# Middle stage: moving the latent-output copies between engines, a shorter softmax-maximum chain, and a new spacing of the projection fill parts

A Trainium2 kernel in raw Bass, reviewed for correctness before it was run.

## The reference

~~~python
import math
import jax, jax.numpy as jnp
from jax import lax
import numpy as np
D_MODEL = 2048
BATCH = 1
SEQ = 512
DEPTH = 1
DEC_BATCH = 8
DEC_SEQ = 8
PAST_LEN = 2048
PAGE_SIZE = 128
N_HEADS = 8
QK_NOPE_DIM = 128
QK_ROPE_DIM = 64
V_HEAD_DIM = 128
Q_RANK = 512
KV_RANK = 256
MLA_WIDTH = N_HEADS * V_HEAD_DIM
MLA_SCALE = (QK_NOPE_DIM + QK_ROPE_DIM) ** -0.5
ROPE_THETA = 10000.0
Q_BLOCK = 128
POOL_GROUPS = 4
POOL_WINDOWS = (2, 4, 8, 16)
POOL_GROUP_DIM = 128
POOL_WIDTH = POOL_GROUPS * POOL_GROUP_DIM
POOL_STATE_LEN = 15
MEM_TOKENS = 256
MEM_HEADS = 4
MEM_HEAD_DIM = 128
MEM_WIDTH = MEM_HEADS * MEM_HEAD_DIM
D_MIX = MLA_WIDTH + POOL_WIDTH + MEM_WIDTH
D_IN = Q_RANK + KV_RANK + QK_ROPE_DIM + POOL_WIDTH + MEM_WIDTH + D_MIX
SPLIT_POINTS = (Q_RANK, Q_RANK + KV_RANK, Q_RANK + KV_RANK + QK_ROPE_DIM,
                Q_RANK + KV_RANK + QK_ROPE_DIM + POOL_WIDTH,
                Q_RANK + KV_RANK + QK_ROPE_DIM + POOL_WIDTH + MEM_WIDTH)
RMS_EPS = 1e-6
kernel_name = "hymba_mla_pool_memory_decode_step"
def rms_norm(x, g):
    xf = x.astype(jnp.float32)
    y = xf * lax.rsqrt(jnp.mean(xf * xf, axis=-1, keepdims=True) + RMS_EPS)
    return (y * g.astype(jnp.float32)).astype(x.dtype)
def rope_tables(pos):
    inv = ROPE_THETA ** (-jnp.arange(0, QK_ROPE_DIM, 2, dtype=jnp.float32) / QK_ROPE_DIM)
    ang = pos.astype(jnp.float32)[:, None] * inv[None, :]
    return jnp.cos(ang), jnp.sin(ang)
def apply_rope(x, cos, sin):
    x1, x2 = jnp.split(x.astype(jnp.float32), 2, axis=-1)
    return jnp.concatenate([x1 * cos - x2 * sin, x1 * sin + x2 * cos], axis=-1).astype(x.dtype)
def project(x, pos, attn_norm, w_in, q_a_norm, w_q_b, kv_a_norm, w_k_b):
    h = rms_norm(x, attn_norm)
    z = jnp.einsum('btd,de->bte', h, w_in)
    q_a, ckv, krope, u, qm, gate = jnp.split(z, SPLIT_POINTS, axis=-1)
    q = jnp.einsum('btr,rhe->bthe', rms_norm(q_a, q_a_norm), w_q_b)
    q_nope, q_rope = q[..., :QK_NOPE_DIM], q[..., QK_NOPE_DIM:]
    cos, sin = rope_tables(pos)
    q_rope = apply_rope(q_rope, cos[:, None, :], sin[:, None, :]) * MLA_SCALE
    krope = apply_rope(krope, cos, sin)
    ckv = rms_norm(ckv, kv_a_norm)
    q_lat = jnp.einsum('bthe,rhe->bthr', q_nope, w_k_b) * MLA_SCALE
    return q_lat, q_rope, ckv, krope, u, qm, gate
def mla_attend(q_lat, q_rope, ckv, krope, mask):
    s = (jnp.einsum('bthr,bsr->bhts', q_lat, ckv)
         + jnp.einsum('bthe,bse->bhts', q_rope, krope)).astype(jnp.float32)
    s = jnp.where(mask[None, None], s, -jnp.inf)
    p = jax.nn.softmax(s, axis=-1).astype(ckv.dtype)
    return jnp.einsum('bhts,bsr->bthr', p, ckv)
def prompt_mla(q_lat, q_rope, ckv, krope):
    b, t = q_lat.shape[0], q_lat.shape[1]
    key_pos = jnp.arange(t)
    def block(i):
        start = i * Q_BLOCK
        ql = lax.dynamic_slice_in_dim(q_lat, start, Q_BLOCK, axis=1)
        qr = lax.dynamic_slice_in_dim(q_rope, start, Q_BLOCK, axis=1)
        qpos = start + jnp.arange(Q_BLOCK)
        mask = key_pos[None, :] <= qpos[:, None]
        return mla_attend(ql, qr, ckv, krope, mask)
    o = lax.map(block, jnp.arange(t // Q_BLOCK))
    return jnp.moveaxis(o, 0, 1).reshape(b, t, N_HEADS, KV_RANK)
def sample_mla(q_lat, q_rope, ckv_new, krope_new, cache_ckv, cache_krope, page_table, layer):
    key_pos = jnp.arange(PAST_LEN + DEC_SEQ)
    q_pos = PAST_LEN + jnp.arange(DEC_SEQ)
    mask = key_pos[None, :] <= q_pos[:, None]
    def one_seq(args):
        ql, qr, ck_new, kr_new, pages = args
        ck = jnp.concatenate([cache_ckv[layer, pages].reshape(-1, KV_RANK).astype(ck_new.dtype), ck_new], axis=0)
        kr = jnp.concatenate([cache_krope[layer, pages].reshape(-1, QK_ROPE_DIM).astype(kr_new.dtype), kr_new], axis=0)
        return mla_attend(ql[None], qr[None], ck[None], kr[None], mask)[0]
    return lax.map(one_seq, (q_lat, q_rope, ckv_new, krope_new, page_table))
def pool_mix(u_ext, n_new, w_pool, pool_scale):
    b, length, _ = u_ext.shape
    uf = u_ext.astype(jnp.float32).reshape(b, length, POOL_GROUPS, POOL_GROUP_DIM)
    cs = jnp.concatenate([jnp.zeros_like(uf[:, :1]), jnp.cumsum(uf, axis=1)], axis=1)
    rows = jnp.arange(length - n_new, length)
    hi = cs[:, rows + 1]
    means = []
    for g, w in enumerate(POOL_WINDOWS):
        lo = jnp.maximum(rows + 1 - w, 0)
        cnt = (rows + 1 - lo).astype(jnp.float32)[None, :, None]
        means.append((hi[:, :, g] - cs[:, lo, g]) / cnt)
    diff = (jnp.stack(means, axis=2) - uf[:, length - n_new:]).astype(u_ext.dtype)
    y = jnp.einsum('btgc,gcd->btgd', diff, w_pool).reshape(b, n_new, POOL_WIDTH)
    return y * pool_scale
def mem_kv(mem, mem_norm, w_mem_kv):
    kv = jnp.einsum('bmd,de->bme', rms_norm(mem, mem_norm), w_mem_kv)
    k, v = jnp.split(kv, 2, axis=-1)
    b, m = mem.shape[0], mem.shape[1]
    return (k.reshape(b, m, MEM_HEADS, MEM_HEAD_DIM), v.reshape(b, m, MEM_HEADS, MEM_HEAD_DIM))
def cross_attend(qm, k, v):
    b, t = qm.shape[0], qm.shape[1]
    q = qm.reshape(b, t, MEM_HEADS, MEM_HEAD_DIM) * (MEM_HEAD_DIM ** -0.5)
    s = jnp.einsum('bthd,bmhd->bhtm', q, k.astype(q.dtype)).astype(jnp.float32)
    p = jax.nn.softmax(s, axis=-1).astype(q.dtype)
    return jnp.einsum('bhtm,bmhd->bthd', p, v.astype(q.dtype)).reshape(b, t, MEM_WIDTH)
def combine(x, o_lat, pool_out, cross_out, gate, w_v_b, w_out):
    b, t = x.shape[0], x.shape[1]
    mla_out = jnp.einsum('bthr,rhd->bthd', o_lat, w_v_b).reshape(b, t, MLA_WIDTH)
    mix = jnp.concatenate([mla_out, pool_out, cross_out], axis=-1) * jax.nn.silu(gate)
    return x + jnp.einsum('bte,ed->btd', mix, w_out)
def setup_inputs(seed: int = 0) -> dict:
    key = jax.random.key(seed)
    ks = jax.random.split(key, 24)
    n_pages = PAST_LEN // PAGE_SIZE
    n_used = DEC_BATCH * n_pages
    n_phys = (n_used * 5) // 4
    nrm = lambda k, shape, scale=1.0: jax.random.normal(k, shape, jnp.float32) * scale
    page_table = jax.random.permutation(ks[5], n_phys)[:n_used].reshape(DEC_BATCH, n_pages).astype(jnp.int32)
    return {
        "x_prompt": nrm(ks[0], (BATCH, SEQ, D_MODEL)),
        "x_sample": nrm(ks[1], (DEC_BATCH, DEC_SEQ, D_MODEL)),
        "mem_prompt": nrm(ks[2], (BATCH, MEM_TOKENS, D_MODEL)),
        "cache_ckv": nrm(ks[3], (DEPTH, n_phys, PAGE_SIZE, KV_RANK)),
        "cache_krope": nrm(ks[4], (DEPTH, n_phys, PAGE_SIZE, QK_ROPE_DIM)),
        "page_table": page_table,
        "state_pool": nrm(ks[6], (DEPTH, DEC_BATCH, POOL_STATE_LEN, POOL_WIDTH)),
        "cache_mem_k": nrm(ks[7], (DEPTH, DEC_BATCH, MEM_TOKENS, MEM_HEADS, MEM_HEAD_DIM)),
        "cache_mem_v": nrm(ks[8], (DEPTH, DEC_BATCH, MEM_TOKENS, MEM_HEADS, MEM_HEAD_DIM)),
        "attn_norm": 1.0 + nrm(ks[9], (DEPTH, D_MODEL), 0.05),
        "mem_norm": 1.0 + nrm(ks[10], (DEPTH, D_MODEL), 0.05),
        "w_in": nrm(ks[11], (DEPTH, D_MODEL, D_IN), D_MODEL ** -0.5),
        "q_a_norm": 1.0 + nrm(ks[12], (DEPTH, Q_RANK), 0.05),
        "w_q_b": nrm(ks[13], (DEPTH, Q_RANK, N_HEADS, QK_NOPE_DIM + QK_ROPE_DIM), Q_RANK ** -0.5),
        "kv_a_norm": 1.0 + nrm(ks[14], (DEPTH, KV_RANK), 0.05),
        "w_k_b": nrm(ks[15], (DEPTH, KV_RANK, N_HEADS, QK_NOPE_DIM), KV_RANK ** -0.5),
        "w_v_b": nrm(ks[16], (DEPTH, KV_RANK, N_HEADS, V_HEAD_DIM), KV_RANK ** -0.5),
        "w_pool": nrm(ks[17], (DEPTH, POOL_GROUPS, POOL_GROUP_DIM, POOL_GROUP_DIM), POOL_GROUP_DIM ** -0.5),
        "pool_scale": 1.0 + nrm(ks[18], (DEPTH, POOL_WIDTH), 0.05),
        "w_mem_kv": nrm(ks[19], (DEPTH, D_MODEL, 2 * MEM_WIDTH), D_MODEL ** -0.5),
        "w_out": nrm(ks[20], (DEPTH, D_MIX, D_MODEL), D_MIX ** -0.5),
        "final_norm": 1.0 + nrm(ks[21], (D_MODEL,), 0.05),
    }
def reference(x_prompt, x_sample, mem_prompt, cache_ckv, cache_krope, page_table, state_pool,
              cache_mem_k, cache_mem_v, attn_norm, mem_norm, w_in, q_a_norm, w_q_b, kv_a_norm,
              w_k_b, w_v_b, w_pool, pool_scale, w_mem_kv, w_out, final_norm):
    pos_p = jnp.arange(SEQ)
    pos_s = PAST_LEN + jnp.arange(DEC_SEQ)
    xp, xs = x_prompt, x_sample
    ckv_p, kr_p, pool_p, mk_p, mv_p, ckv_s, kr_s, pool_s = [], [], [], [], [], [], [], []
    for l in range(DEPTH):
        q_lat, q_rope, ckv, krope, u, qm, gate = project(
            xp, pos_p, attn_norm[l], w_in[l], q_a_norm[l], w_q_b[l], kv_a_norm[l], w_k_b[l])
        o_lat = prompt_mla(q_lat, q_rope, ckv, krope)
        pool_out = pool_mix(u, SEQ, w_pool[l], pool_scale[l])
        mk, mv = mem_kv(mem_prompt, mem_norm[l], w_mem_kv[l])
        cross = cross_attend(qm, mk, mv)
        xp = combine(xp, o_lat, pool_out, cross, gate, w_v_b[l], w_out[l])
        ckv_p.append(ckv)
        kr_p.append(krope)
        pool_p.append(u[:, SEQ - POOL_STATE_LEN:])
        mk_p.append(mk)
        mv_p.append(mv)
        q_lat, q_rope, ckv, krope, u, qm, gate = project(
            xs, pos_s, attn_norm[l], w_in[l], q_a_norm[l], w_q_b[l], kv_a_norm[l], w_k_b[l])
        o_lat = sample_mla(q_lat, q_rope, ckv, krope, cache_ckv, cache_krope, page_table, l)
        u_ext = jnp.concatenate([state_pool[l].astype(u.dtype), u], axis=1)
        pool_out = pool_mix(u_ext, DEC_SEQ, w_pool[l], pool_scale[l])
        cross = cross_attend(qm, cache_mem_k[l], cache_mem_v[l])
        xs = combine(xs, o_lat, pool_out, cross, gate, w_v_b[l], w_out[l])
        ckv_s.append(ckv)
        kr_s.append(krope)
        pool_s.append(u_ext[:, DEC_SEQ:])
    y_prompt = rms_norm(xp, final_norm)
    y_sample = rms_norm(xs, final_norm)
    return (y_prompt, y_sample, jnp.stack(ckv_p), jnp.stack(kr_p), jnp.stack(pool_p),
            jnp.stack(mk_p), jnp.stack(mv_p), jnp.stack(ckv_s), jnp.stack(kr_s), jnp.stack(pool_s))
_drawn_inputs = setup_inputs
def setup_inputs(seed=0):
    import zlib
    import numpy as np
    out = dict(_drawn_inputs(seed))
    spreads = {}
    factors = {'cache_ckv': 3.77,
     'cache_krope': 7.062,
     'q_a_norm': 8.0,
     'pool_scale': 4.781,
     'cache_mem_k': 5.128,
     'cache_mem_v': 4.191}
    for name, (base, spread) in spreads.items():
        noise = np.random.default_rng([zlib.crc32(name.encode()), seed]).standard_normal(out[name].shape)
        drawn = base * np.exp(spread * noise) if base else spread * noise
        out[name] = __import__('jax').numpy.asarray(drawn.astype(out[name].dtype))
    for name, factor in factors.items():
        out[name] = (out[name] * factor).astype(out[name].dtype)
    return out
~~~

## The kernel before

This version passed the check below.

Parts that the change does not touch are left out, as marked.

~~~python
import math
from contextlib import ExitStack
import numpy as np
import concourse.bass as bass
from concourse import mybir
F32 = mybir.dt.float32
F32R = mybir.dt.float32r
I32 = mybir.dt.int32
ALU = mybir.AluOpType
ACT = mybir.ActivationFunctionType
AX = mybir.AxisListType.X
P = 128
D = 2048
SEQ = 512
DB, DS = 8, 8
NS = DB * DS
T = SEQ + NS
TH = T // 2
TT = 5
KD = D // P
PAST, PAGE = 2048, 128
NPAGE = PAST // PAGE
NH, NOPE, ROPE, DV = 8, 128, 64, 128
QR, KVR = 512, 256
KV = KVR + ROPE
SCALE = (NOPE + ROPE) ** -0.5
GR, GW, STATE = 4, (2, 4, 8, 16), 15
MT, MH, MD = 256, 4, 128
MW = MH * MD
MSCALE = MD ** -0.5
EPS = 1e-6
MEM_UNITS = KD
KV_UNITS, KV_K = 6, 3
PGATE, GATE, QM = range(0, 4), range(5, 17), (4, 17, 18, 19)
FEATS, FRONT = 20, 5
BASE = KV_UNITS + MEM_UNITS
UNITS = BASE + 2 * FEATS
FIRST = BASE + 2 * FRONT
SLOT = 1024
RAW, SPL, HI = 4, 2, 3
AHEAD = 2
ORDER = [("f", p) for p in range(2 * AHEAD)]
# ... lines 43 to 46 left out
RING_SLOT = (3, 0, 2, 1)
RING_FREE = (23, 25, 27, 28)
TAKEN = KV_UNITS + AHEAD
PAIRS, TERMS = 4, 7
PRODUCTS = PAIRS * TERMS
LOADS = "abcd"
# ... lines 53 to 58 left out
ROLE = roles()
TERM_ROLE = "abYXcZd"
GATE_TILE = list(range(8, 12)) + list(range(0, 8)) + list(range(12, 16))
GT = 3
UPAD = 16
ULEN = UPAD + SEQ + DB * (STATE + DS)
UEXT = STATE + DS
# ... lines 66 to 71 left out
def kv_rows(c):
    return range(KV_K * c, min(KV_K * c + KV_K, KD))
def unit_width(u):
    return KV * len(kv_rows(u)) if u < KV_UNITS else SLOT
def place(nc, below, name, shape, dtype=F32):
    with nc.sbuf_tensor(f"{name}_below", [P, max(below, 4) // 4], F32):
        if below:
            with nc.sbuf_tensor(name, shape, dtype) as one:
                return one
    with nc.sbuf_tensor(name, shape, dtype) as one:
# ... lines 82 to 89 left out
class Shared:
    def __init__(self, nc):
        self.nc, self.held, self.used = nc, ExitStack(), []
    def sem(self, name):
        one = self.held.enter_context(self.nc.semaphore(name))
# ... lines 95 to 156 left out
X_CHUNKS = ((0, 1), (1, 2), (2, 4), (4, 8), (8, 12), (12, 16))
ROWS = TT + 2
FIRST_X, WARM = 2 * P, 12
SQUARE_AT = {1: 0, 3: 1, 5: 2, 8: 3, 11: 4}
ACT_F = 6
Z_OUT_AT = {6: 1, 14: 2, 23: 3}
DIFF_AT = {5: 0, 9: 1, 12: 2, 16: 3}
PO_AT = {9: 0, 12: 1, 16: 2, 18: 3}
BEND_AT = {7: 0, 10: 1, 17: 2, 25: 3}
POOLED_AFTER = {5: 0, 8: 1, 11: 2, 15: 3}
# ... lines 167 to 171 left out
def front_stage(nc, a, s, block):
    with ExitStack() as ctx:
# ... lines 174 to 213 left out
        ps = ctx.enter_context(nc.psum_tensor("front_acc", [P, 8, 512], F32))
# ... lines 215 to 268 left out
        T_AT, T_HI_AT = {2: 0, 1: 1, 3: 2, 4: 3}, {2: 0, 3: 1, 1: 2, 4: 3}
        T_HI_COUNT, HI_COUNT = {2: 2, 1: 4, 3: 6, 4: 10}, (1, 3, 5, 7, 8, 9)
        T_LO_COUNT, LO_COUNT = {2: 3, 1: 5, 3: 7, 4: 10}, (1, 2, 4, 6, 8, 9)
# ... lines 272 to 561 left out
        def _(dve):
# ... lines 563 to 650 left out
            for k in range(ACT_F, KD):
                dve.tensor_scalar(fs[:, 2 * (k // 8):2 * (k // 8) + 2, k % 8, :], halves(xraw[:, k, :]), gx[:, k:k + 1],
                                  None, ALU.mult).then_inc(x_lo, 1)
            ring_lo(KV_UNITS)
            turned_sum(1)
# ... lines 656 to 668 left out
            for step in range(PRODUCTS):
                n_, i = divmod(step, TERMS)
                A, B, C = [sums_bank(n_, c) for c in "ABC"]
# ... lines 672 to 703 left out
                if step == 12:
# ... lines 705 to 709 left out
                    for r in range(TT):
                        dve.tensor_scalar(x_diag[:, P * r:P * r + P], s.ident[:], rx[:, 3, r:r + 1], None, ALU.mult).then_inc(diag, 1)
                if step == 14:
                    dve.wait_ge(kv_raw, TT)
                    for r in range(TT):
                        m = rows(r)
                        dve.tensor_scalar(s.kvn[0:m, r, :], s.kvn[0:m, r, :], rx[0:m, 3, r:r + 1], None, ALU.mult).then_inc(kv_z, 1)
                if step == 15:
                    dve.wait_ge(bc, 1)
# ... lines 719 to 736 left out
            for j in range(AHEAD + HI, FIRST + 2 - KV_UNITS):
# ... lines 738 to 748 left out
                if j in PO_AT:
                    g = PO_AT[j]
                    dve.wait_ge(pooled, g + 1)
                    if g == 0:
                        dve.wait_ge(sq, ROWS)
                    dve.tensor_scalar(halves(po[:, g, :]), pair_sums, psc[:, g:g + 1], None, ALU.mult).then_inc(pool_out, 1)
                if j in DIFF_AT:
                    g = DIFF_AT[j]
# ... lines 757 to 779 left out
                if j == FIRST - KV_UNITS:
                    dve.wait_ge(s.w_used, FIRST - 2)
                    dve.wait_ge(out, 16 * (6 + DB))
                    for i in range(2):
                        dve.tensor_scalar(memkv[:, i, 0:MW], m_acc(i, 0), rm[:, 8 + i:9 + i], None, ALU.mult).then_inc(evac, 1)
                ring_lo(KV_UNITS + j)
            leave(dve, s)
# ... lines 787 to 900 left out
                if idx in POOLED_AFTER:
                    g = POOLED_AFTER[idx]
                    pe.wait_ge(wp_lo, 1)
                    pe.wait_ge(diff, g + 1)
                    if g:
                        pe.wait_ge(pool_out, g)
                    else:
                        pe.wait_ge(tail_sb, 2)
                    for th_ in range(2):
                        last = product(pe, pair_sums[:, th_, :], (wph[:, g, :], wpl[:, g, :]),
                                       (dhi[:, TH * th_:TH * th_ + TH], dlo[:, TH * th_:TH * th_ + TH]), True, True)
                    last.then_inc(pooled, 1)
def gate_unit(g):
    return KV_UNITS + ORDER.index(("f", 2 * g + 1))
def over_heads(ap, heads):
    return ap.unsqueeze(1).to_broadcast([ap.shape[0], heads, ap.shape[-1]])
QUADS = DB * NPAGE // 4
PW = 2 * KVR + PAGE
KW = PW - KVR
KRING, VRING, HRING = 3, 3, 2
VLAG = 5
STEPS = 4 * DB + 6
HALF = PAST // 2
HEAD_W = 6 * P
DENSE = 4 * (2 * TH + GT * T + T + RAW * SLOT + SPL * SLOT + KD * T + KD)
QPARTS = 12
PARTS = 4 * (FEATS - FRONT)
LONG = (2, 4, 8, 10, 14, 16, 20, 22, 26, STEPS - 1)
assert QPARTS + STEPS + len(LONG) == PARTS
def parts_by(n):
    return QPARTS + n + sum(m in LONG for m in range(n))
def middle_stage(nc, a, s, block):
    with ExitStack() as ctx:
        sem = s.sem
        xhi, xlo, rbc, gt, th = s.xhi, s.xlo, s.rbc, s.gt, s.th
        at = Map(nc, 0)
        ql, qrs = at("q_lat", [P, DB, 2, 2 * NS], F32R), at("q_rope", [P, DB, 2 * NS], F32R)
        ckt_s, krt_s = at("ckt_s", [P, 2 * NS]), at("krt_s", [P, NS])
        vs_hi, vs_lo = at("vs_hi", [P, KVR], F32R), at("vs_lo", [P, KVR], F32R)
        pages = at("pages", [1, DB * NPAGE], I32)
        msk = at("new_mask", [P, 2 * NS - DS])
        gq, cs, sn = at("g_q", [P, 4]), at("cos_s", [NS, 32]), at("sin_s", [NS, 32])
        mx = at("s_max", [P, 2, 8])
        kr_raw = at.at
        kraw = at("k_raw", [P, KRING, 4, KW])
        kr = at("kr_hl", [P, 2, 512], F32R)
        kth = at("kt_hi", [P, HRING, 2, 512], F32R)
        v_raw = at.at
        vraw = at("v_raw", [P, VRING, 4, KVR])
        vh = at("v_hi", [P, HRING, 4, KVR], F32R)
        low = at("s_low", [P, 512])
        sc = at("scores", [P, 2, NS + HALF])
        pt = at("probs_t", [P, NPAGE + 1, 2 * NS], F32R)
        ol, st, inv_s = at("o_lat", [P, KVR]), at("s_stat", [P, 2, 8]), at("s_inv", [NS, 8])
        tails = s.zq[:, :, SEQ:T]
# ... lines 956 to 978 left out
        ps = lambda n, sh: ctx.enter_context(nc.psum_tensor(n, sh, F32))
        z, p_s, p_p, p_o, p_m = ps("z3", [P, 3, 512]), ps("ps_s", [P, 2, 512]), ps("ps_p", [P, 512]), ps("ps_o", [P, 512]), ps("ps_m", [P, 512])
        w_in, tab, pg_in, msk_in = [sem(f"q_w{i}") for i in range(3)], sem("q_tab"), sem("q_pages"), sem("s_mask")
        new, old = slice(SEQ, T), slice(0, SEQ)
# ... lines 983 to 996 left out
        tail_ps, tail_out, tail_sb, tchain, exped = sem("s_tailps"), sem("s_tailout"), sem("s_tailsb"), sem("s_chain"), sem("s_exp")
        nmax, inv, swapped = sem("s_nmax"), sem("s_inv"), sem("s_swap")
        wqr_in, wqr_done = sem("o_wqrin"), sem("o_wqr")
        pa_ps, pb_ps, pc_ps, pt_hi, pt_lo = sem("s_paps"), sem("s_pbps"), sem("s_pcps"), sem("s_pthi"), sem("s_ptlo")
        pv, o_low, o_sb, ot_ps, ot_sb = sem("s_pv"), sem("s_olow"), sem("s_osb"), sem("s_otps"), sem("s_otsb")
        def by_seq(ap, par):
            return ap.rearrange("p (h b t) -> p b h t", h=NH, b=DB)[:, par::2, :, :]
# ... lines 1004 to 1024 left out
        def _(sp):
# ... lines 1026 to 1037 left out
            def refill(p0, p1):
                for p in range(p0, p1):
                    if p % 2:
                        u = FIRST + p // 2 + RAW
                        load_units(sp, a, s, min(u, UNITS), min(u + 1, UNITS))
                    if p % 4 == 2 and p >= 4:
                        store_gate(FRONT + p // 4 - 1)
# ... lines 1045 to 1062 left out
            refill(8, QPARTS)
            for n in range(STEPS):
                if n + KRING < QUADS:
                    load_keys(n + KRING)
# ... lines 1067 to 1106 left out
        def _(act):
            def fill_units(p0, p1):
                for p in range(p0, p1):
                    if p % 2:
                        u = FIRST + p // 2 + SPL
                        split_hi(act, s, min(u, UNITS), min(u + 1, UNITS))
            def fill(p0, p1):
                for p in range(p0, p1):
# ... lines 1115 to 1136 left out
            def exps(b):
                m, e = main(b), sc[own(b), b % 2, 0:NS]
                act.activation(m, m, ACT.Exp, bias=st[:, b % 2, 1:2], scale=SCALE, accum_out=st[:, b % 2, 2:3]).then_inc(exped, 1)
                act.activation(e, e, ACT.Exp, bias=st[own(b), b % 2, 1:2], scale=SCALE,
                               accum_out=st[own(b), b % 2, 3:4]).then_inc(exped, 1)
            enter(act, s, 1, FIRST)
# ... lines 1143 to 1169 left out
            for par in range(2):
                act.activation(hl(qrs[:], 0, par), by_seq(p_m[:], par), ACT.Copy).then_inc(qrt_hi, 1)
                act.activation(pairs(rraw[:], par), by_seq(p_m[:], par), ACT.Copy).then_inc(qrt_hi, 1)
            act.wait_ge(normed, 8)
            act.wait_ge(roped, 4)
            keys_hi(0)
            fill(9, QPARTS)
            for n in range(STEPS):
# ... lines 1178 to 1185 left out
                if n == 0:
                    act.wait_ge(tail_ps, 1)
                    act.activation(tails[:], p_m[:, 0:DB // 2 * NS].rearrange("p (j k) -> p j k", k=NS), ACT.Copy).then_inc(tail_out, 1)
                p0, p1 = parts_by(n), parts_by(n + 1)
                if n:
                    fill_units(min(parts_by(n - 1) + 1, p0), p0)
                    fill_gates(min(parts_by(n - 1) + 1, p0), p0)
                fill(p0, min(p0 + 1, p1))
                if n == STEPS - 3:
                    act.wait_ge(wqr_in, 16)
                    act.activation(s.wqr_hi[:], s.wqr[:], ACT.Copy).then_inc(wqr_done, 1)
                if q == 0 and 2 <= b <= DB + 1:
                    act.wait_ge(pv, 4 * (b - 1))
                    if b >= 3:
                        act.wait_ge(ot_ps, b - 2)
                    act.activation(ol[0:NS, :], p_o[NS:2 * NS, 0:KVR], ACT.Copy).then_inc(o_low, 1)
                if q == 0 and 1 <= b <= DB:
                    act.wait_ge(pa_ps, b)
                    act.activation(pages_of(0, 0), turned_pages(), ACT.Copy).then_inc(pt_hi, 1)
                if q == 1 and 1 <= b <= DB:
                    act.wait_ge(pb_ps, b)
                    act.activation(pages_of(8, 0), turned_pages(), ACT.Copy).then_inc(pt_hi, 1)
                if q == 2 and 1 <= b <= DB:
                    act.wait_ge(pc_ps, b)
                    if b >= 2:
                        act.wait_ge(ot_sb, 2 * (b - 1))
                    act.activation(pt[:, 16, 0:NS], p_m[:, own(b - 1)], ACT.Copy).then_inc(pt_hi, 1)
                if n == STEPS - 1:
                    fill_gates(min(p0 + 1, p1), p1)
                    fill_units(min(p0 + 1, p1), p1)
                m = n - VLAG + 1
                if 0 <= m < QUADS:
                    values_hi(m)
                if q == 3 and b < DB:
                    act.wait_ge(nmax, b + 1)
                    exps(b)
            act.wait_ge(o_low, DB)
            leave(act, s)
        @block.vector
        def _(dve):
            n = [0]
            def link(ins):
                n[0] += 1
                ins.then_inc(chain, 1)
                dve.wait_ge(chain, n[0])
            t = [0]
            def tlink(ins):
                t[0] += 1
                ins.then_inc(tchain, 1)
                dve.wait_ge(tchain, t[0])
            def fill_sums(p0, p1):
                for p in range(p0, p1):
                    j, hf = FRONT + p // 4, p % 2
                    if p % 4 == 1 and p >= 4 and j - 1 in GATE:
                        q = j - 1 - GATE[0]
                        g = gt[:, gate_slot(j - 1), :]
                        dve.wait_ge(bent, q + 1)
                        dve.scalar_tensor_tensor(out=g, in0=th[:], scalar=1.0, in1=g, op0=ALU.add, op1=ALU.mult).then_inc(gated, 1)
                    if p % 4 >= 2 and p < PARTS - 1:
                        if hf:
                            dve.wait_ge(s.w_used, FIRST + p // 2 + 1)
                        else:
                            dve.wait_ge(half, p // 4 + 1)
                        acc = z[:, (2 * j + hf) % 3, 0:TH]
                        if j in GATE:
# ... lines 1251 to 1257 left out
            def fill_units(p0, p1):
                for p in range(p0, p1):
                    if p % 2:
                        u = FIRST + p // 2 + SPL
                        split_lo(dve, s, min(u, UNITS), min(u + 1, UNITS))
            def fill(p0, p1):
                for p in range(p0, p1):
# ... lines 1265 to 1287 left out
            dve.wait_ge(summed, 1)
            link(dve.tensor_scalar(v[:, new], p_m[:, 0:NS], 1.0 / QR, EPS, ALU.mult, ALU.add))
            dve.wait_ge(rooted, 1)
            link(dve.reciprocal(r[:, new], root[:, new]))
# ... lines 1292 to 1325 left out
                                      ALU.subtract).then_inc(lat_lo, 1)
            for par in range(2):
                dve.wait_ge(qrt_hi, 2 * par + 2)
                dve.tensor_tensor(hl(qrs[:], 1, par), pairs(rraw[:], par), f32(hl(qrs[:], 0, par)), ALU.subtract).then_inc(qrt_lo, 1)
            fill(8, 9)
            keys_lo(0)
            fill(9, QPARTS)
            dve.wait_ge(msk_in, 32)
            dve.wait_ge(zeros, 6)
            for n_ in range(STEPS):
                b, q = divmod(n_, 4)
                if n_ + 1 < QUADS:
                    keys_lo(n_ + 1)
                if n_:
                    fill_sums(min(parts_by(n_ - 1) + 1, parts_by(n_)), parts_by(n_))
                if n_ < QUADS:
                    dve.wait_ge(sc_low, n_ + 1)
                    if q == 0 and b >= 2:
                        dve.wait_ge(pc_ps, b - 1)
                    at, c = own(q), q // 2
                    dve.tensor_tensor_reduce(out=main(b, 512 * c, 512 * c + 512)[at], in0=p_s[0:NS, n_ % 2, :],
                                             in1=low[0:NS, :], scale=1.0, scalar=-3.0e38, op0=ALU.add, op1=ALU.max,
                                             accum_out=mx[at, b % 2, c:c + 1]).then_inc(sc_sb, 1)
                if q == 3 and b < DB:
                    dve.wait_ge(sc_sb, n_ + 1)
                    r_ = st[:, b % 2, :]
                    tlink(dve.reduce_max(r_[:, 0:1], mx[:, b % 2, 0:3], AX))
                    tlink(dve.tensor_scalar(r_[:, 4:5], r_[:, 0:1], -SCALE, None, ALU.mult))
                    dve.tensor_copy(r_[0:NS, 5:6], r_[NS:P, 4:5]).then_inc(swapped, 1)
                    dve.tensor_copy(r_[NS:P, 5:6], r_[0:NS, 4:5]).then_inc(swapped, 1)
                    dve.wait_ge(swapped, 2 * b + 2)
                    dve.tensor_tensor(r_[:, 1:2], r_[:, 4:5], r_[:, 5:6], ALU.min).then_inc(nmax, 1)
                if q == 0 and b < DB:
                    dve.wait_ge(tail_out, 1)
                    at = own(b)
                    dve.tensor_tensor_reduce(out=sc[at, b % 2, 0:NS], in0=tails[at, b // 2, :], in1=msk[at, NS - DS - DS * b:2 * NS - DS - DS * b],
                                             scale=1.0, scalar=-3.0e38, op0=ALU.add, op1=ALU.max,
                                             accum_out=mx[at, b % 2, 2:3]).then_inc(tail_sb, 1)
                    dve.wait_ge(tail_sb, b + 1)
                p0, p1 = parts_by(n_), parts_by(n_ + 1)
                if n_:
                    fill_units(min(parts_by(n_ - 1) + 1, p0), p0)
                fill(p0, min(p0 + 1, p1))
                if q == 0 and 2 <= b <= DB + 1:
                    dve.wait_ge(o_low, b - 1)
                    dve.wait_ge(inv, b - 1)
                    tlink(dve.tensor_tensor(ol[0:NS, :], p_o[0:NS, 0:KVR], ol[0:NS, :], ALU.add))
                    dve.tensor_scalar(ol[0:NS, :], ol[0:NS, :], inv_s[:, b % 2:b % 2 + 1], None, ALU.mult).then_inc(o_sb, 1)
                if q == 2 and 1 <= b <= DB:
                    dve.wait_ge(pt_hi, 3 * b)
                    dve.tensor_tensor(pt[:, 16, NS:2 * NS], p_m[:, own(b - 1)], f32(pt[:, 16, 0:NS]),
                                      ALU.subtract).then_inc(pt_lo, 1)
                if q == 0 and 1 <= b <= DB:
                    dve.wait_ge(pt_hi, 3 * b - 2)
                    dve.tensor_tensor(pages_of(0, 1), turned_pages(), f32(pages_of(0, 0)), ALU.subtract).then_inc(pt_lo, 1)
                if q == 1 and 2 <= b <= DB + 1:
                    dve.wait_ge(ot_ps, b - 1)
                    if b <= DB:
                        dve.wait_ge(pc_ps, b)
                    for c in range(2):
                        dve.tensor_copy(s.olt[:, c, :, b - 2, :],
                                        p_m[:, P * (1 + c):P * (1 + c) + NS].rearrange("p (h t) -> p h t", h=NH)).then_inc(ot_sb, 1)
                if q == 1 and 1 <= b <= DB:
                    dve.wait_ge(pt_hi, 3 * b - 1)
                    dve.tensor_tensor(pages_of(8, 1), turned_pages(), f32(pages_of(8, 0)), ALU.subtract).then_inc(pt_lo, 1)
                    r_ = st[:, (b - 1) % 2, :]
                    dve.wait_ge(exped, 2 * b)
                    tlink(dve.tensor_tensor(r_[:, 6:7], r_[:, 2:3], r_[:, 3:4], ALU.add))
                    tlink(dve.tensor_copy(r_[0:NS, 7:8], r_[NS:P, 6:7]))
                    tlink(dve.tensor_tensor(r_[0:NS, 7:8], r_[0:NS, 6:7], r_[0:NS, 7:8], ALU.add))
                    dve.reciprocal(inv_s[:, (b - 1) % 2:(b - 1) % 2 + 1], r_[0:NS, 7:8]).then_inc(inv, 1)
                if n_ == STEPS - 1:
                    fill_sums(min(p0 + 1, p1), p1)
                    fill_units(min(p0 + 1, p1), p1)
                if n_ == STEPS - 2:
                    dve.wait_ge(wqr_done, 1)
                    dve.tensor_tensor(s.wqr_lo[:], s.wqr[:], f32(s.wqr_hi[:]), ALU.subtract).then_inc(wqr_done, 1)
                m = n_ - VLAG + 1
                if 0 <= m < QUADS:
                    values_lo(m)
            dve.wait_ge(wqr_done, 2)
            dve.wait_ge(ot_sb, 2 * DB)
            leave(dve, s)
        @block.tensor
        def _(pe):
            def fill(p0, p1):
                for p in range(p0, p1):
                    u, hf = FIRST + p // 2, p % 2
                    j, second = FRONT + p // 4, p % 4 >= 2
                    if hf == 0:
                        wait_split(pe, s, u)
                    g = 2 * (p // 4) + hf
                    if not second and g >= 3:
                        pe.wait_ge(z_out, g - 2)
                    w = split_pair(s, u)
                    for kk in range(8):
                        k = kk + 8 * second
                        last = product(pe, z[:, (2 * j + hf) % 3, 0:TH], [x[:, P * kk:P * kk + P] for x in w],
                                       (xhi[:, k, TH * hf:TH * hf + TH], xlo[:, k, TH * hf:TH * hf + TH]), k == 0, k == KD - 1)
                    if hf:
                        last.then_inc(s.w_used, 1)
                    elif second:
                        last.then_inc(half, 1)
            pe.wait_ge(s.left, 4)
            for c in range(2):
                pe.transpose(p_s[:, 0, NS * c:NS * c + NS], s.kvn[0:NS, 4, P * c:P * c + P], s.ident[0:NS, 0:NS])
            pe.transpose(p_s[0:ROPE, 0, 2 * NS:3 * NS], s.kvn[0:NS, 4, KVR:KV], s.ident[0:NS, 0:NS]).then_inc(kt_ps, 1)
            fill(0, 1)
            pe.wait_ge(pre_new, 2)
            pe.matmul(p_m[:, 0:NS], s.ones[:], sq[:, 0, new], start=True, stop=True).then_inc(summed, 1)
            fill(1, 2)
            pe.wait_ge(pre_old, 2)
# ... lines 1438 to 1470 left out
            for h in range(NH):
                last = pe.transpose(p_m[:, NS * h:NS * h + NS], qrt[:, h, :], s.ident[0:NS, 0:NS])
            last.then_inc(qrt_ps, 1)
            fill(9, QPARTS)
            pe.wait_ge(lat_lo, 4)
            pe.wait_ge(qrt_lo, 2)
            for n in range(STEPS):
                b, q = divmod(n, 4)
                p0, p1 = parts_by(n), parts_by(n + 1)
# ... lines 1480 to 1491 left out
                if n == 0:
                    pe.wait_ge(zeros, 1)
                    for j in range(DB // 2):
                        out = p_m[:, NS * j:NS * j + NS]
                        for c in range(2):
                            for o in (0, NS):
# ... lines 1498 to 1500 left out
                    last.then_inc(tail_ps, 1)
                fill(p0, min(p0 + 1, p1))
                if q == 1 and 2 <= b <= DB + 1:
                    pe.wait_ge(o_sb, b - 1)
                    if b >= 3:
                        pe.wait_ge(ot_sb, 2 * (b - 2))
                    for c in range(2):
                        last = pe.transpose(p_m[:, P * (1 + c):P * (2 + c)], ol[:, P * c:P * c + P], s.ident[:])
                    last.then_inc(ot_ps, 1)
                if q == 1 and 1 <= b <= DB:
                    pe.wait_ge(pt_lo, 3 * b - 2)
# ... lines 1512 to 1517 left out
                    else:
                        pe.wait_ge(ot_ps, b - 1)
                    pe.transpose(p_m[:, 0:P], sc[:, (b - 1) % 2, 0:P], s.ident[:]).then_inc(pc_ps, 1)
                m = n - VLAG
                if 0 <= m < QUADS:
# ... lines 1523 to 1538 left out
                if q == 0 and 1 <= b <= DB:
# ... lines 1540 to 1544 left out
                    last.then_inc(pa_ps, 1)
                fill(min(p0 + 1, p1), p1)
def rope_heads(dve, link, q, cos, sin, tmp, out, heads, roped):
    q1, q2 = q[:, :, 0:32], q[:, :, 32:64]
# ... lines 1549 to 1561 left out
TRI = [P * (i * (i + 1)) // 2 for i in range(5)]
GROWS = MH * DS
QSTEP = GROWS + DS
EARLY = 5
LASTH = NH - 1
PT_AT = (0, 4 * P, 7 * P, 9 * P)
KH, KPAIRS = KD // 2, KD // 4
Q1, Q2, Q5, Q6, Q3, Q7, Q4 = range(7)
HALF_UNITS = 7 * KPAIRS
OUT_UNITS = 2 * HALF_UNITS
OSPL = 4
LOADED = {Q1: (0, 0), Q2: (1, 0), Q3: (1, 1)}
GROWN = {Q5: (0, 1, 1), Q6: (1, 1, 1), Q7: (0, 1, 1), Q4: (1, 0, 2)}
CHAIN = {Q1: (0, 0), Q5: (0, 1), Q6: (0, 2), Q4: (0, 3), Q2: (1, 0), Q3: (1, 1), Q7: (1, 2)}
ADDED = {Q1: 1, Q2: 2, Q5: 3, Q6: 4, Q3: 5, Q7: 7, Q4: 8}
P_READ, S0_READ, S1_READ, S_READS = 1, 4, 7, 7
COL = {0: 0, 1: 1, 4: 2, 2: 3, 3: 4}
# ... lines 1579 to 1584 left out
SUMS = [(Q5, 0), (Q6, 0), (Q7, 0), (Q5, 1), (Q6, 1), (Q7, 1), (Q3, 0), (Q3, 1)]
PIECES = {14: (10,), 15: (11,), 16: (12,), 17: (13,), 18: (14,), 20: (15,)}
ADD_AT = {10: Q1, 12: Q2, 15: Q5, 19: Q6, 23: Q3, 27: Q7}
class Tiles:
    BASE = 39040
    A11 = [(44160, 46208), (182016, 184064), (177920, 179968), (186112, 151936)]
    A = {Q2: (188160, 196352), Q5: (64640, 72832), Q6: (48256, 56448), Q3: (135552, 143744), Q7: (119168, 127360),
         Q4: (212736, 220928)}
    SPLIT = [(106880, 110976), (115072, 40064), (161536, 165632), (169728, 173824)]
    RAW = [[81792, 85888, 89984, 94592], [98688, 102784, 153984, None]]
    Y1 = {(0, 0): 44160, (0, 1): 182016, (1, 1): 177920, (1, 0): 188160}
    def __init__(self, nc, mix):
# ... lines 1597 to 1603 left out
        room = mix[:].rearrange("p k t -> p (k t)")
        self.raw = [[room[:, 3072:4096] if o is None else at(o, f"o_raw{c}{i}", [P, 1024], F32)[:] for i, o in enumerate(offs)]
                    for c, offs in enumerate(self.RAW)]
        self.raw_first = at(225024, "o_raw_first", [P, 1024], F32)[:]
# ... lines 1608 to 1640 left out
def attention_stage(nc, a, s, block):
    with ExitStack() as ctx:
        sem = s.sem
        W = HEAD_W
# ... lines 1645 to 1676 left out
        ps = lambda n, sh: ctx.enter_context(nc.psum_tensor(n, sh, F32))
# ... lines 1678 to 1686 left out
        w_hi, w_lo, qk_ps, qk_hi, qk_lo = sem("a_whi"), sem("a_wlo"), sem("a_qkps"), sem("a_qkhi"), sem("a_qklo")
        sc_ps, nmax, exped, inv, scaled = sem("a_scps"), sem("a_nmax"), sem("a_exp"), sem("a_inv"), sem("a_scaled")
        kv_in = sem("c_kv")
        ms_ps, m_nm, m_exp, m_inv, m_div = sem("c_sps"), sem("c_nmax"), sem("c_exp"), sem("c_inv"), sem("c_div")
# ... lines 1691 to 1709 left out
        BANK = {Q1: xbank, Q6: xbank, Q7: xbank, Q2: ybank, Q4: ybank, Q5: zbank, Q3: zbank}
# ... lines 1711 to 1775 left out
        def piece_free(eng, x):
# ... lines 1777 to 1780 left out
            elif x == 3:
                eng.wait_ge(qk_ps, 2 * NH)
                eng.wait_ge(nmax, 4 * NH)
            elif x < 6:
                eng.wait_ge(ms_ps, MH)
# ... lines 1786 to 1886 left out
        def _(pool):
# ... lines 1888 to 1904 left out
            for n in range(2):
                v = yt.ys[:, n, :, :]
                pool.tensor_scalar(v, v, yt.st[0:NS, 7, 2:3], None, ALU.mult).then_inc(s_scaled, 1)
        @block.scalar
        def _(act):
# ... lines 1910 to 1935 left out
            def exps(h, i):
                act.wait_ge(nmax, 4 * h + i + 1)
                act.activation(p_rows(h, i), p_rows(h, i), ACT.Exp, bias=st[:, h % 2, 0, i:i + 1], scale=-1.0,
                               accum_out=st[:, h % 2, 1, i:i + 1]).then_inc(exped, 1)
# ... lines 1940 to 2230 left out
        def _(dve):
# ... lines 2232 to 2362 left out
            def maxima(h, i):
# ... lines 2364 to 2367 left out
                dve.tensor_tensor_reduce(out=p_rows(h, i), in0=sc_rows(i, n), in1=msk[:, SEQ - n:SEQ],
                                         scale=-SCALE, scalar=3.0e38, op0=ALU.add, op1=ALU.min,
                                         accum_out=st[:, h % 2, 0, i:i + 1]).then_inc(nmax, 1)
            def inverses(h):
                dve.wait_ge(exped, 4 * h + 4)
# ... lines 2373 to 2397 left out
            def m_maxima(n):
                dve.wait_ge(ms_ps, n + 1)
                link(dve.tensor_reduce(mst[:, n % 2, 0, :], m_bank(n).rearrange("p a (i m) -> p (a i) m", m=MT), AX, ALU.max))
                dve.tensor_scalar(mst[:, n % 2, 1, :], mst[:, n % 2, 0, :], -MSCALE, None, ALU.mult).then_inc(m_nm, 1)
            def m_divide(n):
                dve.wait_ge(m_exp, 4 * n + 4)
                dve.reciprocal(mst[:, n % 2, 3, :], mst[:, n % 2, 2, :]).then_inc(m_inv, 1)
                dve.wait_ge(m_inv, n + 1)
                for i in range(4):
                    dve.tensor_scalar(m_probs(n)[:, i, :], m_probs(n)[:, i, :], mst[:, n % 2, 3, i:i + 1], None, ALU.mult).then_inc(m_div, 1)
            def m_turned(n, u):
                dve.wait_ge(mt_hi, 2 * n + u + 1)
# ... lines 2410 to 2415 left out
            def g_maxima():
                dve.wait_ge(u_used, 8)
                link(dve.tensor_reduce(gst[:, 0, :], both(p_g), AX, ALU.max))
                dve.tensor_scalar(gst[:, 1, :], gst[:, 0, :], -MSCALE, None, ALU.mult).then_inc(g_nm, 1)
            def g_divide():
                dve.wait_ge(g_exp, 2)
                link(dve.reciprocal(gst[:, 3, :], gst[:, 2, :]))
                for g in range(2):
                    dve.tensor_scalar(gp[:, g, :], gp[:, g, :], gst[:, 3, g:g + 1], None, ALU.mult).then_inc(g_sc, 1)
            def g_gate(g):
                dve.wait_ge(ge_ps, g + 1)
# ... lines 2427 to 2622 left out
            for i in (0, 1):
                v = tile_block(i, 1, 1)
                dve.tensor_scalar(v, v, yt.st[:, 7, COL[i]:COL[i] + 1], None, ALU.mult).then_inc(yscaled, 1)
            gl, gr = yt.gf[:, 512:1024], yt.gf[:, 1536:D]
            cols, halves = [slice(COL[i], COL[i] + 1) for i in (2, 3)], [slice(256 * c, 256 * c + 256) for c in range(2)]
# ... lines 2628 to 2637 left out
            def scale_left(n):
                w, r = tile_block(2 + n, 1, 1), yt.st[:, 7, cols[n]]
                dve.scalar_tensor_tensor(out=w, in0=w, scalar=r, in1=gr, op0=ALU.mult, op1=ALU.mult).then_inc(yscaled, 1)
                dve.wait_ge(y_last, 1 if n == 0 else 3)
                dve.tensor_scalar(yt.yo[n], yt.yo[n], r, None, ALU.mult).then_inc(yscaled, 1)
            dve.wait_ge(tile_done, 1)
            dve.wait_ge(added, 8 + ADDED[Q7])
# ... lines 2645 to 2670 left out
        def _(pe):
# ... lines 2672 to 2722 left out
            def scores(h, i):
# ... lines 2724 to 2727 left out
                if h:
                    pe.wait_ge(nmax, 4 * (h - 1) + max(i, 1) + 1)
                else:
                    pe.wait_ge(tq_lo, 2 * i + 2)
# ... lines 2732 to 2769 left out
            def m_score(n):
                if n >= 2:
                    pe.wait_ge(m_exp, 4 * (n - 1))
                else:
                    pe.wait_ge(ct_lo, 3)
                    pe.wait_ge(qa_lo, 4 + MH)
                    pe.wait_ge(nmax, 4 * NH)
                for i in range(4):
                    rows = slice(P * i, P * i + P)
# ... lines 2779 to 2800 left out
            def g_scores(g):
                pe.wait_ge(qa_hi, 4 + MH + 1 + MH * g + MH)
                pe.wait_ge(nmax, 4 * NH)
                pe.wait_ge(u_in[g], 64)
                for h in range(MH):
# ... lines 2806 to 2850 left out
            def sample_free(n, m):
# ... lines 2852 to 2861 left out
                elif m == Q5:
                    if n:
                        pe.wait_ge(sampled, S_READS + P_READ)
                    else:
                        pe.wait_ge(g_mixed, 2 * MH)
            def y_tile(u, t, cols=slice(0, 512), bank=None):
                n, m, kp = out_unit(u)
                hi_, lo_ = split_slot(u)
                begins, rows = m not in (Q6, Q7, Q3), slice(P * t, P * t + P)
                for kk in range(2):
# ... lines 2872 to 2877 left out
                    w = [half[:, 512 * kk + cols.start:512 * kk + cols.stop] for half in (hi_, lo_)]
                    last = product(pe, (BANK[m] if bank is None else bank)[:, t, cols], (v[0][:, rows], v[1][:, rows]), w, begins and k == 0, k == KH - 1, not begins)
                return last
            def y_sample(u):
# ... lines 2882 to 2906 left out
            for h in range(NH):
                for c in range(2):
                    for o in (0, NS):
                        last = pe.matmul(p_o[o:o + NS, NS * h:NS * h + NS], s.wvb[:, c, DV * h + o:DV * h + o + NS],
                                         s.olt[:, c, h, :, :].rearrange("p b t -> p (b t)"), start=c == 0, stop=c == 1)
            last.then_inc(vb_ps, 1)
            rope_queries(0)
# ... lines 2914 to 3050 left out
def build(nc, a):
    with ExitStack() as ctx:
        sb = lambda n, sh, dt=F32: ctx.enter_context(nc.sbuf_tensor(n, sh, dt))
        s = Shared(nc)
        sem = s.sem
        always = lambda n: ctx.enter_context(nc.semaphore(n))
# ... lines 3057 to 3063 left out
        s.spill = nc.dram_tensor("gate_spill", [KD, P, T], F32, kind="Internal").ap()
# ... lines 3065 to 3068 left out
        with ExitStack() as mid:
            mb = lambda n, sh, dt=F32: mid.enter_context(nc.sbuf_tensor(n, sh, dt))
# ... lines 3071 to 3082 left out
            s.u_last = place(nc, 0, "u_last", [P, ULEN])
            s.olt = mb("o_lat_t", [P, 2, NH, DB, DS])
            with ExitStack() as dense:
                fb = lambda n, sh, dt=F32: dense.enter_context(nc.sbuf_tensor(n, sh, dt))
# ... lines 3087 to 3100 left out
OUTPUTS = (("o_y_p", (1, SEQ, D)), ("o_y_s", (DB, DS, D)), ("o_ckv_p", (1, 1, SEQ, KVR)), ("o_kr_p", (1, 1, SEQ, ROPE)),
           ("o_pool_p", (1, 1, STATE, MW)), ("o_mk", (1, 1, MT, MH, MD)), ("o_mv", (1, 1, MT, MH, MD)),
           ("o_ckv_s", (1, DB, DS, KVR)), ("o_kr_s", (1, DB, DS, ROPE)), ("o_pool_s", (1, DB, STATE, MW)))
FLAT = {"o_y_p": (SEQ, D), "o_y_s": (NS, D), "o_ckv_p": (SEQ, KVR), "o_kr_p": (SEQ, ROPE), "o_pool_p": (STATE, MW),
# ... lines 3105 to 3122 left out
def laid_out(x_prompt, x_sample, mem_prompt, cache_ckv, cache_krope, page_table, state_pool, cache_mem_k, cache_mem_v,
# ... lines 3124 to 3132 left out
    o = QR + KV
    feats = [None] * FEATS
    for i, j in enumerate(QM):
        feats[j] = w[:, o + MW + P * i:o + MW + P * i + P]
# ... lines 3137 to 3142 left out
    pos = np.concatenate([np.arange(SEQ), np.tile(PAST + np.arange(DS), DB), np.zeros(TT * P - T)]).astype(np.float32)
    inv = np.float32(10000.0) ** (-np.arange(0, ROPE, 2, dtype=np.float32) / np.float32(ROPE))
    ang = (pos[:, None] * inv[None, :]).reshape(TT, P, ROPE // 2).transpose(1, 0, 2)
    count = np.stack([np.minimum(np.arange(UPAD) + 1, w_) for w_ in GW]).astype(np.float32)
    return {
# ... lines 3148 to 3167 left out
def kernel(**inputs):
# ... lines 3169 to 3172 left out
    a = {n: nc.dram_tensor(f"in_{n}", v.shape, mybir.dt.from_np(v.dtype), kind="ExternalInput").ap() for n, v in arrays.items()}
    for n, _ in OUTPUTS:
        a[n] = nc.dram_tensor(n, FLAT[n], F32, kind="ExternalOutput").ap()
# ... lines 3176 to 3179 left out
~~~

## The change

The change takes work off the Vector engine in the paged-attention loop. The two PSUM-to-SBUF copies that write the transposed latent output `s.olt` move to the Scalar engine. The negated row maximum is formed with one dependent instruction fewer, by folding the `-SCALE` multiply into the cross-half swap and into a `scalar_tensor_tensor`. The steps that carry two projection parts are respaced to every third step, so each double step holds the two second-half parts of one feature.

~~~diff
--- before.py
+++ after.py
@@ -924,9 +924,9 @@
 HEAD_W = 6 * P
 DENSE = 4 * (2 * TH + GT * T + T + RAW * SLOT + SPL * SLOT + KD * T + KD)
 QPARTS = 12
 PARTS = 4 * (FEATS - FRONT)
-LONG = (2, 4, 8, 10, 14, 16, 20, 22, 26, STEPS - 1)
+LONG = (*range(2, 29, 3), STEPS - 1)
 assert QPARTS + STEPS + len(LONG) == PARTS
 def parts_by(n):
     return QPARTS + n + sum(m in LONG for m in range(n))
 def middle_stage(nc, a, s, block):
@@ -1215,12 +1215,20 @@
                     fill_units(min(p0 + 1, p1), p1)
                 m = n - VLAG + 1
                 if 0 <= m < QUADS:
                     values_hi(m)
+                if q == 1 and 2 <= b <= DB + 1:
+                    act.wait_ge(ot_ps, b - 1)
+                    if b <= DB:
+                        act.wait_ge(pc_ps, b)
+                    for c in range(2):
+                        act.activation(s.olt[:, c, :, b - 2, :],
+                                       p_m[:, P * (1 + c):P * (1 + c) + NS].rearrange("p (h t) -> p h t", h=NH), ACT.Copy).then_inc(ot_sb, 1)
                 if q == 3 and b < DB:
                     act.wait_ge(nmax, b + 1)
                     exps(b)
             act.wait_ge(o_low, DB)
+            act.wait_ge(ot_sb, 2 * DB)
             leave(act, s)
         @block.vector
         def _(dve):
             n = [0]
@@ -1349,13 +1357,13 @@
                 if q == 3 and b < DB:
                     dve.wait_ge(sc_sb, n_ + 1)
                     r_ = st[:, b % 2, :]
                     tlink(dve.reduce_max(r_[:, 0:1], mx[:, b % 2, 0:3], AX))
-                    tlink(dve.tensor_scalar(r_[:, 4:5], r_[:, 0:1], -SCALE, None, ALU.mult))
-                    dve.tensor_copy(r_[0:NS, 5:6], r_[NS:P, 4:5]).then_inc(swapped, 1)
-                    dve.tensor_copy(r_[NS:P, 5:6], r_[0:NS, 4:5]).then_inc(swapped, 1)
+                    dve.tensor_scalar(r_[0:NS, 5:6], r_[NS:P, 0:1], -SCALE, None, ALU.mult).then_inc(swapped, 1)
+                    dve.tensor_scalar(r_[NS:P, 5:6], r_[0:NS, 0:1], -SCALE, None, ALU.mult).then_inc(swapped, 1)
                     dve.wait_ge(swapped, 2 * b + 2)
-                    dve.tensor_tensor(r_[:, 1:2], r_[:, 4:5], r_[:, 5:6], ALU.min).then_inc(nmax, 1)
+                    dve.scalar_tensor_tensor(out=r_[:, 1:2], in0=r_[:, 0:1], scalar=-SCALE, in1=r_[:, 5:6],
+                                             op0=ALU.mult, op1=ALU.min).then_inc(nmax, 1)
                 if q == 0 and b < DB:
                     dve.wait_ge(tail_out, 1)
                     at = own(b)
                     dve.tensor_tensor_reduce(out=sc[at, b % 2, 0:NS], in0=tails[at, b // 2, :], in1=msk[at, NS - DS - DS * b:2 * NS - DS - DS * b],
@@ -1377,15 +1385,8 @@
                                       ALU.subtract).then_inc(pt_lo, 1)
                 if q == 0 and 1 <= b <= DB:
                     dve.wait_ge(pt_hi, 3 * b - 2)
                     dve.tensor_tensor(pages_of(0, 1), turned_pages(), f32(pages_of(0, 0)), ALU.subtract).then_inc(pt_lo, 1)
-                if q == 1 and 2 <= b <= DB + 1:
-                    dve.wait_ge(ot_ps, b - 1)
-                    if b <= DB:
-                        dve.wait_ge(pc_ps, b)
-                    for c in range(2):
-                        dve.tensor_copy(s.olt[:, c, :, b - 2, :],
-                                        p_m[:, P * (1 + c):P * (1 + c) + NS].rearrange("p (h t) -> p h t", h=NH)).then_inc(ot_sb, 1)
                 if q == 1 and 1 <= b <= DB:
                     dve.wait_ge(pt_hi, 3 * b - 1)
                     dve.tensor_tensor(pages_of(8, 1), turned_pages(), f32(pages_of(8, 0)), ALU.subtract).then_inc(pt_lo, 1)
                     r_ = st[:, (b - 1) % 2, :]
@@ -1403,9 +1404,8 @@
                 m = n_ - VLAG + 1
                 if 0 <= m < QUADS:
                     values_lo(m)
             dve.wait_ge(wqr_done, 2)
-            dve.wait_ge(ot_sb, 2 * DB)
             leave(dve, s)
         @block.tensor
         def _(pe):
             def fill(p0, p1):
~~~

## The check

The check is the build for the chip, then a run in the instruction-level simulator with its race detector on. The run must end, and the outputs must be finite and agree with the reference within bounds. The ways it can end:

A. it passes
B. a data race: two accesses to the same memory (SBUF, PSUM or DRAM) that nothing orders, a PSUM bank conflict among them
C. a semaphore race: a wait that different increments can meet, or an increment or clear that is not ordered with a wait and can change what the wait sees
D. deadlock or hang: instructions wait on each other for ever, whether the build finds the cycle, the simulator stops, or the run times out
E. NaN or inf turns up in an output or on the way
F. wrong values: finite, but they differ from the reference by more than the check allows
G. a read of memory that was never written or still holds another tile's data, or an access out of bounds
H. the build refuses the kernel: no space, an operand or instruction that the hardware rules do not allow, or a check of the builder such as low-precision accumulation
I. the chip stops the program with an error

## The review, before the run

**`p_m` bank, the riskiest place.** PE writes it twice at step `4b+1`: the `ol` transposes (`ot_ps`), then the `sc` transpose (`pc_ps`). ACT now reads columns `P*(1+c)` of it for `s.olt`.
- PE then ACT: ACT waits `ot_ps, b - 1` and, for `b <= DB`, `pc_ps, b`. PE has therefore finished both writes before ACT touches the bank.
- ACT then PE: PE's next write to the bank is at `b+1`, behind `pe.wait_ge(ot_sb, 2 * (b - 2))`. With b+1 in place of b that is `2*(b-1)`, exactly the count after ACT's two copies at b.
- ACT then DVE: DVE reads `p_m[:, own(b - 1)]` at q==2 after `pt_hi, 3 * b`. ACT raises that only after its own `ot_sb, 2 * (b - 1)` wait and its `pt[:, 16, 0:NS]` copy.
- DVE then ACT at the next b: DVE's q==2 read precedes its `o_sb`, PE waits `o_sb`, and ACT waits the following `ot_ps`. No ACT/DVE overlap on the bank remains.

**`ot_sb` counts.** There are eight trips (b = 2..9), two increments each, 16 in all, from ACT alone. PE's largest wait is 14. ACT ends on `ot_sb, 2 * DB` before `leave`, so dropping DVE's final wait does not let the stage end early. Step 37 is b=9, q=1, so the last trip runs.

**DVE's lost waits.** DVE no longer waits for `ot_ps` or `pc_ps` at q==1.
- Reuse of `sc` keeps its own `pc_ps, b - 1` wait at q==0.
- Writes to `ol` follow `o_low`, which ACT raises after `ot_ps, b - 2`.
- `pages_of(8, 1)` follows `pt_hi`, which follows `pb_ps`.
- Keys and scores already ran at b=0 and b=1 without these waits.

**Deadlock.** At step `4b+1` ACT blocks on PE's same step. Up to `pc_ps`, the visible PE waits are `o_sb, b-1` and `pt_lo, 3b-2` (both DVE step 4b), `ot_sb` (ACT step `4b-3`), PE's own `ot_ps, b - 1`, and the fill waits. ACT's `pt_hi` for pages 8–15 is issued before the new block, so DVE is not held by it.

**`LONG`.** `range(2, 29, 3)` gives 2, 5, …, 26: nine entries plus 37, and 12+38+10 = 60 = `PARTS`. `parts_by` differs from the old schedule only at n = 5, 11, 17, 23, by one part. Double steps hold parts 14/15, 18/19, 22/23, …, 46/47, and 58/59.
- Part 18 (step 5) needs the split from part 15, finished by ACT and DVE at step 3.
- Part 20 (step 6) needs the split from part 17 (step 4) and the sum of part 15.
- Part 21 (step 7) needs the sum of part 18 (step 5).
- Part 22 (step 8) needs the split from part 19, done at step 6.
- Doubles now fall on q==1 and q==3. There PE's second fill follows the value matmuls, and DVE waits for that fill at the start of the next step. A cycle would need the first value quad to wait for `pt_lo, 3*b` (DVE step `4b+2`). Its pages need only `3b-2`. The lines of that block are not shown, so this place deserves the least trust.

**Softmax maximum.** `r_[:, 0:1]` is complete before both swaps because of `tlink`. The swaps write disjoint halves of column 5, and `swapped, 2 * b + 2` covers both. `min(-SCALE*own, -SCALE*other)` is the old value. In the visible code column 4 had no other reader. Reuse two sequences later is ordered by `nmax`, then `exped`. `tchain` waits are counted in Python, so one link fewer is consistent.

**Operand rules.** The partition shift 64↔0 was already done by `tensor_copy`. The `scalar_tensor_tensor` inputs both start at partition 0, which avoids the different-quadrant hazard in the Trainium skill's "VectorE: DVE Perf Modes". ScalarE may read PSUM, and the output shape `[P, 8, 8]` matches the input view. `s.olt` is F32 as before.

**Numerics.** The copies are the same values on another engine, and the products are the same values. No new rounding of consequence appears.

Chances: A 88%, B 4%, C 1%, D 4%, E 0.5%, F 1%, G 0.5%, H 0.8%, I 0.2%.

Forecast: A

## The result

The version passed the check. It also gave the right result on a Trainium2 chip.

## Which parts matter

Each of these was run through the same check:

- the change without its part at lines 1219 to 1219 (from `if q == 3 and b < DB:`) of the kernel before: deadlocked ("DeadlockException: Deadlock detected! / simulate(): machine quiescent with 51 timeline(s) still parked — deadlock: /   core 0 I-15396: parked on DeviceAcquire { device: Engine { engine: DVE, component: WAIT_STAGE }, role: OTHER, parts: DeviceParts { mask: 65535, mode: 0 } }")
- the change without its part at lines 1353 to 1357 (from `tlink(dve.tensor_scalar(r_[:, 4:5], r_[:, 0:1], -SCALE, None, ALU.mult`) of the kernel before: passed the check
- the change without its part at lines 1381 to 1387 (from `if q == 1 and 2 <= b <= DB + 1:`) of the kernel before: failed with a data race ("PsumBankConflict: PSUM bank conflict (core 0): Activation READ(ps_m) and the earlier DVE READ(ps_m) both use PSUM bank 7, partitions 0-31, and nothing orders them: the earlier instruction is DVE instruction #384 and engine Activation is only synchronized with DVE instructions through #379. Two engines may not access one 2048-byte PSUM bank within the same 32-partition quadrant at the same time, reads included and whether or not their bytes overlap (here partitions 0-127 on DVE and 0-127 on Activation): the bank is one single-ported RAM per partition and ")

## Why

The version passes because the copies of `s.olt` moved as a whole. Work, waits and increments left the Vector engine together, and every other use of `p_m` that the loop shows is ordered with the moved copies by a chain of semaphores.

**The `p_m` bank.** At step `4b+1` PE writes it twice, raising `ot_ps` and then `pc_ps`. The Scalar engine reads it only after `act.wait_ge(ot_ps, b - 1)` and, for `b <= DB`, `act.wait_ge(pc_ps, b)`.

PE's next write comes one sequence later, behind `pe.wait_ge(ot_sb, 2 * (b - 2))`. For `b+1` that asks for `2(b-1)`, the count after the two copies of `b`.

The Vector engine reads the bank at q==2 behind `dve.wait_ge(pt_hi, 3 * b)`. The Scalar engine gives that increment only after its own copies. In the other direction, the Vector engine's `o_sb`, PE's wait on it and the next `ot_ps` close the loop.

**The run that kept the Vector engine's block (lines 1381 to 1387).** Both engines then copied out of `p_m` after the same two waits, and nothing ordered one against the other. The tool reported a conflict on "PSUM bank 7" between "Activation READ(ps_m) and the earlier DVE READ(ps_m)". Two reads are enough, as the Trainium skill's "PSUM — Partial Sum Buffer" also states. `ot_sb` would also have risen by four per sequence, so waits on it could have passed too early.

**The run without the Scalar engine's block (line 1219).** No shown line then increments `ot_sb`. In code order, step 10 (b = 2, q = 2) on the Scalar engine has `act.wait_ge(ot_sb, 2 * (b - 1))`, which asks for 2, ahead of the copy that brings `pt_hi` to 6. On the Vector engine, step 10 has `dve.wait_ge(pt_hi, 3 * b)`, which asks for 6. So the Scalar engine waits for a count that never comes, and the Vector engine waits for the Scalar engine. The tool reported 51 parked timelines, the first one printed being in the Vector engine's wait stage. These two runs show that adding one block and removing the other are a single edit.

**Counts.** The trips b = 2 to 9 give 16 increments of `ot_sb`. PE asks for at most 14, and the Scalar engine's last wait asks for 16. The guard `if b <= DB:` matters: `pc_ps` stops at 8, so without the guard the trip b = 9 would wait for a ninth (not run).

**Softmax maximum.** Leaving this part out also passed, so the old and new chains are both right with the rest of the change. Column 0 is finished by `tlink` before the swaps, and `swapped, 2 * b + 2` covers both swaps before the `scalar_tensor_tensor`. `min(-SCALE*own, -SCALE*other)` is the old value.

**`LONG`.** Nine entries plus step 37 make ten, and 12 + 38 + 10 = 60 = `PARTS`, as the assert demands. `parts_by` differs from the old table only at n = 5, 11, 17 and 23, by one part. The assert checks the number of parts, not where they fall.

**Not settled.** No run changes `LONG` alone, drops the new final `act.wait_ge(ot_sb, 2 * DB)`, or restores the Vector engine's final wait. The passing run shows that the whole works, not how much margin each of these has. Nothing shown measures speed.

## On a chip

The result states that this version was also right on a Trainium2 chip, so the outcome itself is not left open by the simulator. The ordering on `p_m` does not rest on timing, because each crossing between engines traced above goes through a semaphore in the code. Nothing shown says how often it ran on the chip or how fast.

## The review in hindsight

The forecast was right. The deciding step was following `p_m` from engine to engine, in particular "ACT raises that only after its own `ot_sb, 2 * (b - 1)` wait and its `pt[:, 16, 0:NS]` copy". That is what keeps the two engines' reads apart, and the run that kept the Vector engine's copies shows what happens when two such reads are unordered. The `ot_sb` count (16 given, 14 the largest PE wait) fits the passing run, and the run in which no increments were left deadlocked.

There are two small weaknesses. "Doubles now fall on q==1 and q==3" is too broad: only steps 5, 11, 17 and 23 moved, while 2, 8, 14, 20 and 26 are still on q==0 or q==2 and step 37 was already on q==1. "Keys and scores already ran at b=0 and b=1 without these waits" is not proof for later trips, where buffers are in use again. The `pc_ps, b - 1` and `o_low` chains quoted beside it are the real argument for `sc` and `ol`.

The place named as least trustworthy, the moved double steps beside the value matmuls, gave no trouble. No run isolates it.

## What to carry to other kernels

When a PSUM read moves from one engine to another, check the bank against every other reader as well as against the writer: two engines reading one bank in the same quadrant conflict if nothing orders them. Move the increments with the work, and count them again for each waiter. With both copies kept this kernel raced, and with both gone it deadlocked. Where a wait disappears from the old engine, find the other semaphore chain that still orders each buffer it used to cover.
